# A change to a kernel

A Trainium2 kernel in Tile. Each change is traced through the code before it is run; then its result is given, and at the end why.

## The inputs

From the reference program:

~~~python
D_MODEL = 2048
BATCH = 1
SEQ = 256
DEPTH = 1
MEM_TOKENS = 256
ML_HEADS = 6
ML_DQK = 128
ML_DV = 256
ML_CONV = 4
ML_CHUNK = 64
RET_HEADS = 6
RET_DQK = 128
RET_DV = 256
RET_CHUNK = 64
XA_HEADS = 4
XA_DH = 256
ROPE_BASE = 10000.0
EPS = 1e-6
N_BRANCH = 3
ML_QK = ML_HEADS * ML_DQK
ML_V = ML_HEADS * ML_DV
RET_QK = RET_HEADS * RET_DQK
RET_V = RET_HEADS * RET_DV
XA_W = XA_HEADS * XA_DH
IN_SIZES = (ML_QK, ML_QK, ML_V, ML_V, ML_V, ML_HEADS, ML_HEADS,
            RET_QK, RET_QK, RET_V, RET_V, XA_W, XA_W, N_BRANCH * D_MODEL)
N_IN = sum(IN_SIZES)
kernel_name = "hybrid_mlstm_retention_memxattn_gated"
_drawn_inputs = setup_inputs
def setup_inputs(seed: int = 0) -> dict:
    key = jax.random.key(seed)
    ks = jax.random.split(key, 17)
    f32 = jnp.float32
    def nrm(k, shape, scale):
        return jax.random.normal(k, shape, f32) * scale
    x = nrm(ks[0], (BATCH, SEQ, D_MODEL), 1.0)
    mem = nrm(ks[1], (BATCH, MEM_TOKENS, D_MODEL), 1.0)
    positions = jnp.broadcast_to(jnp.arange(SEQ, dtype=jnp.int32), (BATCH, SEQ))
    ln_g = 1.0 + nrm(ks[2], (DEPTH, D_MODEL), 0.02)
    mem_ln_g = 1.0 + nrm(ks[3], (DEPTH, D_MODEL), 0.02)
    w_in = nrm(ks[4], (DEPTH, D_MODEL, N_IN), D_MODEL ** -0.5)
    f_off = sum(IN_SIZES[:6])
    b_in = nrm(ks[5], (DEPTH, N_IN), 0.01)
    b_in = b_in.at[:, f_off:f_off + ML_HEADS].add(jnp.linspace(3.0, 6.0, ML_HEADS, dtype=f32))
    conv_w = nrm(ks[6], (DEPTH, ML_CONV, 2 * ML_QK), ML_CONV ** -0.5)
    conv_b = nrm(ks[7], (DEPTH, 2 * ML_QK), 0.01)
    ml_hnorm_g = 1.0 + nrm(ks[8], (DEPTH, ML_V), 0.02)
    ret_hnorm_g = 1.0 + nrm(ks[9], (DEPTH, RET_V), 0.02)
    w_mem_kv = nrm(ks[10], (DEPTH, D_MODEL, 2 * XA_W), D_MODEL ** -0.5)
    w_br_ml = nrm(ks[11], (DEPTH, ML_V, D_MODEL), ML_V ** -0.5)
    w_br_ret = nrm(ks[12], (DEPTH, RET_V, D_MODEL), RET_V ** -0.5)
    w_br_xa = nrm(ks[13], (DEPTH, XA_W, D_MODEL), XA_W ** -0.5)
    w_out = nrm(ks[14], (DEPTH, D_MODEL, D_MODEL), D_MODEL ** -0.5)
    final_g = 1.0 + nrm(ks[15], (D_MODEL,), 0.02)
    return {"x": x, "mem": mem, "positions": positions, "ln_g": ln_g, "mem_ln_g": mem_ln_g,
            "w_in": w_in, "b_in": b_in, "conv_w": conv_w, "conv_b": conv_b,
            "ml_hnorm_g": ml_hnorm_g, "ret_hnorm_g": ret_hnorm_g, "w_mem_kv": w_mem_kv,
            "w_br_ml": w_br_ml, "w_br_ret": w_br_ret, "w_br_xa": w_br_xa, "w_out": w_out,
            "final_g": final_g}
def setup_inputs(seed=0):
    import zlib
    import numpy as np
    out = dict(_drawn_inputs(seed))
    spreads = {}
    factors = {'ln_g': 3.907,
     'mem_ln_g': 30.419,
     'conv_b': 64.0,
     'ml_hnorm_g': 200.0,
     'ret_hnorm_g': 135.775,
     'final_g': 20.598}
    for name, (base, spread) in spreads.items():
        noise = np.random.default_rng([zlib.crc32(name.encode()), seed]).standard_normal(out[name].shape)
        drawn = base * np.exp(spread * noise) if base else spread * noise
        out[name] = __import__('jax').numpy.asarray(drawn.astype(out[name].dtype))
    for name, factor in factors.items():
        out[name] = (out[name] * factor).astype(out[name].dtype)
    return out
~~~

## The kernel

This version passes the check below.

~~~python
import numpy as np
from contextlib import ExitStack
import concourse.bass as bass
import concourse.tile as tile
from concourse import mybir
from concourse._compat import with_exitstack
F32 = mybir.dt.float32
F32R = mybir.dt.float32r
I32 = mybir.dt.int32
AF = mybir.ActivationFunctionType
ALU = mybir.AluOpType
AX = mybir.AxisListType
PSUM = bass.MemoryType.PSUM
P = 128
D = 2048
T = 256
NKT = D // P
NML = 6
NXA = 4
EPS = 1e-6
NEG = -1e30
LA = 3
NSPLIT = 4
NRAW = 3
NWARM = 10
CST_W = NKT + 48 + 12 * 3 + 1 + 64 + P + P
def _cols():
    qk, v = 768, 1536
    o_mlq = 0
    o_mlk = o_mlq + qk
    o_mlv = o_mlk + qk
    o_mlo = o_mlv + v
    o_mlz = o_mlo + v
    o_i = o_mlz + v
    o_f = o_i + 6
    o_rq = o_f + 6
    o_rk = o_rq + qk
    o_rv = o_rk + qk
    o_rz = o_rv + v
    o_xq = o_rz + v
    o_xz = o_xq + 1024
    o_g = o_xz + 1024
    def r(a, n):
        return list(range(a, a + n))
    ch = []
    def branch(b, wname):
        order = "g0 g1 g2 g3 b0 b1 b2 b3" if b == 2 else "g0 g1 g2 b0 g3 b1 b2 b3"
        for kind, c in ((x[0], int(x[1])) for x in order.split()):
            if kind == "g":
                ch.append(("g", (b, c), "w_in", r(o_g + 2048 * b + 512 * c, 512)))
            else:
                ch.append(("br", (b, c), wname, r(512 * c, 512)))
    for p in range(2):
        ch.append(("mk", p, "w_mem_kv", r(512 * p, 512)))
        ch.append(("mv", p, "w_mem_kv", r(1024 + 512 * p, 512)))
    for p in range(2):
        ch.append(("xq", p, "w_in", r(o_xq + 512 * p, 512)))
        ch.append(("xz", p, "w_in", r(o_xz + 512 * p, 512)))
        if p == 0:
            ch.append(("if", 0, "w_in", r(o_f, 6) + r(o_i, 6)))
    branch(2, "w_br_xa")
    for p in range(3):
        ch.append(("mqk", p, "w_in", r(o_mlq + 256 * p, 256) + r(o_mlk + 256 * p, 256)))
        ch.append(("mvv", p, "w_in", r(o_mlv + 512 * p, 512)))
        ch.append(("mo", p, "w_in", r(o_mlo + 512 * p, 512)))
        ch.append(("mz", p, "w_in", r(o_mlz + 512 * p, 512)))
    branch(0, "w_br_ml")
    for p in range(3):
        ch.append(("rqk", p, "w_in", r(o_rq + 256 * p, 256) + r(o_rk + 256 * p, 256)))
        ch.append(("rvv", p, "w_in", r(o_rv + 512 * p, 512)))
        ch.append(("rz", p, "w_in", r(o_rz + 512 * p, 512)))
    branch(1, "w_br_ret")
    for c in range(3):
        ch.append(("out", c, "w_out", r(512 * c, 512)))
    for c in range(2):
        ch.append(("fin", c, "w_out", r(1536 + 256 * c, 256)))
    return ch
_ROWS = {"w_in": 2048, "w_mem_kv": 2048, "w_br_xa": 1024, "w_br_ml": 1536, "w_br_ret": 1536, "w_out": 2048}
class Job:
    def __init__(self, gen, deps=()):
        self.gen = gen
        self.deps = [d for d in deps if d is not None]
        self.rest = 0
        self.done = False
    def ready(self):
        return all(d.done for d in self.deps)
    def step(self):
        try:
            self.rest = next(self.gen) or 0
        except StopIteration:
            self.done = True
class Background:
    def __init__(self):
        self.jobs = []
        self.turn = 0
    def add(self, gen, deps=()):
        j = Job(gen, deps)
        self.jobs.append(j)
        return j
    def step(self):
        act = [j for j in self.jobs if j.ready()][:2]
        if not act:
            return
        self.turn += 1
        awake = [j for j in act if not j.rest]
        for j in act:
            j.rest = max(j.rest - 1, 0)
        if not awake:
            return
        j = awake[self.turn % len(awake)]
        j.step()
        if j.done:
            self.jobs.remove(j)
    def finish(self, jobs):
        while any(not j.done for j in jobs):
            self.step()
@with_exitstack
def body(ctx, tc, A, out):
    nc = tc.nc
    V, S, G, PE = nc.vector, nc.scalar, nc.gpsimd, nc.tensor
    sb = ctx.enter_context(tc.tile_pool(name="sb", bufs=1))
    pp = ctx.enter_context(tc.tile_pool(name="pp", bufs=1, space=PSUM))
    ctx.enter_context(tc.manual_schedule())
    names = {}
    def til(tag, shape, dt=F32, bufs=1):
        names[tag] = names.get(tag, 0) + 1
        return sb.tile(shape, dt, tag=tag, name=f"{tag}_{names[tag]}", bufs=bufs)
    def bank(tag="bg", bufs=4):
        names[tag] = names.get(tag, 0) + 1
        return pp.tile([P, 512], F32, tag=tag, name=f"{tag}_{names[tag]}", bufs=bufs)
    def stage(w=512):
        return til("st", [P, 512], bufs=4)[:, :w]
    def f32(ap):
        return ap.bitcast(F32)
    bg = Background()
    jobs = {}
    chunks = _cols()
    stream = []
    wi = 0
    aux = {6: [("ss", "mem", 0, 0)], 7: [("ss", "mem", 1, 1)], 10: [("xT", "x", 0, 0)], 11: [("xT", "x", 1, 1)],
           15: [("ss", "x", 0, 0)], 17: [("ss", "x", 1, 1)]}
    for ci, (kind, idx, wname, cols) in enumerate(chunks):
        if kind == "if":
            stream.append(("if", ci, 0))
            continue
        for kg in range(_ROWS[wname] * len(cols) // (P * D)):
            stream.append(("w", ci, kg, wi))
            wi += 1
    NS = len(stream)
    raws = {}
    halves = {}
    memG = til("memG", [P, NKT])
    S.dma_start(memG, A["mem_ln_g"])
    memraw = til("aTl", [P, NKT, T])
    ones = til("ones", [P, P])
    G.memset(ones, 1.0)
    nhalf = til("nhalf", [P, 4])
    G.memset(nhalf, -0.5)
    S.copy(til("warm", [P, 1]), ones[:, 0:1])
    wps = bank()
    for _ in range(NWARM):
        PE.matmul(wps[:, :P], lhsT=ones, rhs=ones, start=True, stop=True)
    memTh = til("mgd", [P, NKT, T], F32R)
    memTl = til("oT1", [P, NKT, T], F32R)
    scr = til("gs", [P, 12, 256])
    aux_buf = [til("oT2", [P, D]), scr[:, :8, :].rearrange("p a t -> p (a t)")]
    def dma(si):
        e = stream[si]
        t = til("raw", [P, D], bufs=NRAW)
        raws[si] = t
        if e[0] == "w" and e[3] == 6:
            nc.sync.dma_start(cst, A["cst"])
            nc.sync.dma_start(posi, A["positions"])
        if e[0] == "w" and e[3] == 20:
            jobs["trig",] = bg.add(trig_job())
        if e[0] == "w":
            src = A["w"][e[3]]
            if si == 0:
                for k in range(4):
                    nc.sync.dma_start(memraw[:, k, :], A["memT"][:, k, :])
                    nc.sync.dma_start(t[:, k * 512:(k + 1) * 512], src[:, k * 512:(k + 1) * 512])
            elif si < NRAW:
                for k in range(2):
                    kt = 4 * si + 2 * k
                    nc.sync.dma_start(memraw[:, kt:kt + 2, :], A["memT"][:, kt:kt + 2, :])
                    nc.sync.dma_start(t[:, k * 1024:(k + 1) * 1024], src[:, k * 1024:(k + 1) * 1024])
            else:
                nc.sync.dma_start(t, src)
        elif e[0] == "if":
            nc.sync.dma_start(t, A["w_if"])
        if e[0] == "w":
            for x in aux.get(e[3], ()):
                src = A[x[1]][x[2]] if x[0] == "ss" else A["xT"][:, x[2] * D:(x[2] + 1) * D]
                nc.sync.dma_start(aux_buf[x[3]], src)
    for si in range(NRAW):
        dma(si)
    nc.sync.dma_start(memraw[:, 4 * NRAW:, :], A["memT"][:, 4 * NRAW:, :])
    cst = til("cst", [P, CST_W])
    off = [0]
    def part(w):
        off[0] += w
        return cst[:, off[0] - w:off[0]]
    xG, convw, convb = part(NKT), part(48).rearrange("p (b k) -> p b k", k=4), part(12)
    hg = {"ml_hnorm_g": part(12), "ret_hnorm_g": part(12)}
    bif, freq, ident, mask = part(1), part(64), part(P), part(P)
    posi = til("posi", [P, 2], I32)
    dret = [None]
    aTh = til("aTh", [P, NKT, T], F32R)
    aTl = til("aTl", [P, NKT, T], F32R)
    ssq = {n: til("ss_" + n, [P, 2]) for n in ("mem", "x")}
    rms = {n: til("r_" + n, [P, 2]) for n in ("mem", "x")}
    def split_act(h, l, src, g):
        S.activation(h, src, AF.Copy, bias=0.0, scale=g)
        V.scalar_tensor_tensor(l, src, g, f32(h), op0=ALU.mult, op1=ALU.subtract)
    def split_one(wh, wl, raw):
        S.copy(wh, raw)
        V.tensor_tensor(wl, raw, f32(wh), op=ALU.subtract)
    units, extra = [], []
    for si, e in enumerate(stream):
        if e[0] == "w":
            for x in aux.get(e[3], ()):
                extra.extend((x, i) for i in range(4 if x[0] == "xT" else 1))
        for hf in range(2):
            units.append((si, hf))
            if extra:
                units.append(extra.pop(0))
    def split(u):
        si, hf = units[u]
        if isinstance(si, tuple):
            split_aux(si, hf)
            return
        e = stream[si]
        raw = raws[si]
        if e[0] == "w":
            wh = til("wh", [P, 1024], F32R, bufs=NSPLIT)
            wl = til("wl", [P, 1024], F32R, bufs=NSPLIT)
            first = e[1] == 0
            if first:
                for k in range(2):
                    kt = e[2] * 4 + hf * 2 + k
                    split_act(memTh[:, kt, :], memTl[:, kt, :], memraw[:, kt, :], memG[:, kt:kt + 1])
                    a, b = hf * 1024 + k * 512, hf * 1024 + k * 512 + 512
                    split_one(wh[:, k * 512:(k + 1) * 512], wl[:, k * 512:(k + 1) * 512], raw[:, a:b])
            else:
                split_one(wh, wl, raw[:, hf * 1024:(hf + 1) * 1024])
            halves[u] = (wh, wl)
        elif e[0] == "if":
            wh = til("wh", [P, 1024], F32R, bufs=NSPLIT)
            src = raw[:, hf * 1024:(hf + 1) * 1024]
            S.copy(wh, src)
            s3, w3 = (x.rearrange("p (k c) -> p k c", c=P) for x in (src, wh))
            V.tensor_tensor(w3[:, :, 64:102], s3[:, :, 0:38], f32(w3[:, :, 0:38]), op=ALU.subtract)
            halves[u] = (wh, None)
    def split_aux(e, hf):
        raw = aux_buf[e[3]]
        if e[0] == "ss":
            n, tb = e[1], e[2]
            S.activation(raw, raw, AF.Square, accum_out=ssq[n][:, tb:tb + 1])
            if tb == 1:
                V.tensor_scalar(ssq[n], ssq[n], 1.0 / D, EPS, op0=ALU.mult, op1=ALU.add)
                G.tensor_tensor(rms[n], ssq[n], nhalf[:, :2], op=ALU.pow)
        else:
            for k in range(2 * hf, 2 * hf + 2):
                kt = e[2] * 8 + k
                split_act(aTh[:, kt, :], aTl[:, kt, :], raw[:, k * T:(k + 1) * T], xG[:, kt:kt + 1])
    cosT = til("cosT", [P, 2, 64])
    sinT = til("sinT", [P, 2, 64])
    inv2pi = _inv2pi_parts()
    def trig_job():
        posf = til("posf", [P, 2])
        G.tensor_copy(posf, posi)
        ang, a1, a2, pr, fr, acc, it = (
            scr[:, 8 + i // 2, (i % 2) * P:(i % 2 + 1) * P] for i in range(7))
        a1, it = a1.bitcast(F32R), it.bitcast(I32)
        for tb in range(2):
            G.tensor_scalar(ang[:, tb * 64:(tb + 1) * 64], freq, posf[:, tb:tb + 1], None, op0=ALU.mult)
        yield
        yield
        S.copy(a1, ang)
        yield
        G.tensor_tensor(a2, ang, f32(a1), op=ALU.subtract)
        def wrap(x):
            G.tensor_copy(it, x)
            G.tensor_copy(fr, it)
            G.tensor_tensor(x, x, fr, op=ALU.subtract)
        yield
        first = True
        for c in reversed(inv2pi):
            for a in (a2, a1):
                if first:
                    G.tensor_scalar(acc, f32(a), c, None, op0=ALU.mult)
                    wrap(acc)
                    first = False
                else:
                    G.tensor_scalar(pr, f32(a), c, None, op0=ALU.mult)
                    wrap(pr)
                    G.tensor_tensor(acc, acc, pr, op=ALU.add)
                    wrap(acc)
                yield
                yield
        big = 12582912.0
        for dst, off in ((sinT, 0.0), (cosT, 0.25)):
            if off:
                yield
                G.tensor_scalar(acc, acc, off, None, op0=ALU.add)
            G.tensor_scalar(fr, acc, big, None, op0=ALU.add)
            G.tensor_scalar(fr, fr, big, None, op0=ALU.subtract)
            G.tensor_tensor(pr, acc, fr, op=ALU.subtract)
            G.tensor_scalar(pr, pr, 0.49999997, -0.49999997, op0=ALU.min, op1=ALU.max)
            yield
            yield
            S.activation(dst.rearrange("p a b -> p (a b)"), pr, AF.Sin, bias=0.0, scale=6.2831853)
        yield
    MT = til("MT", [P, T], F32R)
    sel = til("sel", [P, NML], F32R)
    cT = til("cT", [P, 2, P])
    enm = til("enm", [P, 2, NML])
    def gate_rows_job(psif):
        rows = iter(range(8))
        R = lambda: scr[:, next(rows), :]
        RT = R()
        G.memset(RT, 0.0)
        rb = bank()
        for tb in range(2):
            dg = stage(128)
            V.tensor_scalar(dg, ident, rms["x"][:, tb:tb + 1], None, op0=ALU.mult)
            PE.matmul(rb[:, tb * P:(tb + 1) * P], lhsT=ones, rhs=dg, start=True, stop=True)
        rbs = R()
        S.copy(rbs, rb[:, :T])
        fi = R()[:38]
        S.copy(fi, psif[64:102, :T])
        V.tensor_tensor(fi, fi, psif[:38, :T], op=ALU.add)
        V.tensor_tensor(fi, fi, rbs[:38], op=ALU.mult)
        V.tensor_scalar(fi, fi, bif[:38, 0:1], None, op0=ALU.add)
        yield
        f = fi[:6]
        ti = R()[:6]
        V.tensor_copy(ti, fi[32:38])
        e = R()[:6]
        V.scalar_tensor_tensor(e, f, -1.0, f, op0=ALU.mult, op1=ALU.max)
        S.activation(e, e, AF.Exp, bias=0.0, scale=-1.0)
        u = R()[:6]
        V.tensor_scalar(u, e, 1.0, None, op0=ALU.add)
        ln = R()[:6]
        S.activation(ln, u, AF.Ln)
        V.tensor_scalar(u, u, 1.0, None, op0=ALU.subtract)
        V.tensor_tensor(e, e, u, op=ALU.subtract)
        yield
        V.tensor_tensor(ln, ln, e, op=ALU.add)
        lf = u
        V.scalar_tensor_tensor(lf, f, 0.0, ln, op0=ALU.min, op1=ALU.subtract)
        b = R()[:6]
        for tb in range(2):
            sl = slice(tb * P, (tb + 1) * P)
            V.tensor_tensor_scan(b[:, sl], ones[:6], lf[:, sl], 0.0, op0=ALU.mult, op1=ALU.add)
        a = RT[:6]
        V.tensor_tensor(a, ti, b, op=ALU.subtract)
        yield
        zero = rbs
        G.memset(zero, 0.0)
        G.tensor_copy(MT, zero)
        V.tensor_tensor(sel, ident[:, 0:6], ident[:, 32:38], op=ALU.add)
        M = zero[:6]
        V.tensor_tensor_scan(M[:, :P], a[:, :P], a[:, :P], 0.0, op0=ALU.max, op1=ALU.max)
        mp = til("mp", [P, 1])[:6]
        V.tensor_tensor(mp, b[:, P - 1:P], M[:, P - 1:P], op=ALU.add)
        V.tensor_tensor_scan(M[:, P:], a[:, P:], a[:, P:], mp, op0=ALU.max, op1=ALU.max)
        V.tensor_scalar(RT[32:38, :P], a[:, :P], b[:, P - 1:P], None, op0=ALU.add)
        V.scalar_tensor_tensor(RT[64:70], b, -1.0, M, op0=ALU.mult, op1=ALU.subtract)
        V.tensor_copy(MT[:6], M)
        V.tensor_tensor(MT[32:38], M, f32(MT[:6]), op=ALU.subtract)
        yield
        ps = bank()
        for tb in range(2):
            PE.transpose(ps[:, tb * P:(tb + 1) * P], RT[:, tb * P:(tb + 1) * P], ident)
        S.copy(cT.rearrange("p a b -> p (a b)"), ps[:, :T])
        S.activation(enm, cT[:, :, 64:70], AF.Exp)
        yield
    tr = {}
    vals = {}
    gz = {}
    outT = {}
    def evac(ps, bias, dst, r):
        V.scalar_tensor_tensor(dst, ps, r, bias, op0=ALU.mult, op1=ALU.add)
    def transposes_job(us, dst, off=0, tbs=(0, 1)):
        yield
        for tb in tbs:
            ps = bank()
            for j in range(4):
                PE.transpose(ps[:, j * P:(j + 1) * P], us[tb][:, j * P:(j + 1) * P], ident)
            S.copy(dst[:, :, off + tb * P:off + (tb + 1) * P], ps.rearrange("p (j t) -> p j t", j=4))
            yield
    def xa_core(h):
        p, hh = divmod(h, 2)
        kT, qT, v, z = tr["k", p], tr["q", p], vals["x", p], gz["x", p]
        ps = bank()
        for tb in range(2):
            for db in range(2):
                PE.matmul(ps[:, tb * T:(tb + 1) * T], lhsT=qT[:, 2 * hh + db, tb * P:(tb + 1) * P],
                          rhs=kT[:, 2 * hh + db, :], start=db == 0, stop=db == 1)
        nm = til("nm", [P, 2], bufs=2)
        sm = til("sm", [P, 2], bufs=2)
        V.tensor_reduce(nm, ps.rearrange("p (a m) -> p a m", a=2), axis=AX.X, op=ALU.max, negate=True)
        V.tensor_scalar(nm, nm, 0.0625, None, op0=ALU.mult)
        pr = til("core", [P, 512], bufs=4)
        for tb in range(2):
            S.activation(pr[:, tb * T:(tb + 1) * T], ps[:, tb * T:(tb + 1) * T], AF.Exp,
                         bias=nm[:, tb:tb + 1], scale=0.0625, accum_out=sm[:, tb:tb + 1])
        V.reciprocal(sm, sm)
        yield
        ps = bank()
        for tb in range(2):
            for mb in range(2):
                c = (tb * 2 + mb) * P
                PE.transpose(ps[:, c:c + P], pr[:, tb * T + mb * P:tb * T + (mb + 1) * P], ident)
        pT = til("core", [P, 512], bufs=4)
        S.copy(pT, ps)
        yield
        ps = bank()
        o = til("core", [P, 512], bufs=4)
        for tb in range(2):
            for mb in range(2):
                c = (tb * 2 + mb) * P
                PE.matmul(ps[:, tb * T:(tb + 1) * T], lhsT=pT[:, c:c + P],
                          rhs=v[:, mb, hh * T:(hh + 1) * T], start=mb == 0, stop=mb == 1)
        for tb in range(2):
            V.scalar_tensor_tensor(o[:, tb * T:(tb + 1) * T], ps[:, tb * T:(tb + 1) * T], sm[:, tb:tb + 1],
                                   z[:, tb, hh * T:(hh + 1) * T], op0=ALU.mult, op1=ALU.mult)
        yield
        yield from out_transposes(o, h, None)
    def out_transposes(o, h, g):
        x = til("tx", [P, 4, 4, 32], bufs=2)
        y = til("ty", [P, 4, 4, 32], bufs=2)
        V.transpose(x.rearrange("p b c i -> p c b i"), o.rearrange("p (c b j) -> p c b j", b=4, j=32))
        yield
        for a in range(4):
            for b in range(4):
                nc.sync.dma_start(y[32 * b:32 * b + 32, a], x[32 * a:32 * a + 32, b])
        yield 4
        for db in range(2):
            k = 2 * h + db
            src = y.rearrange("p a (t d) i -> p d t a i", d=2)[:, db]
            hv, lv = (out_part(n, k)[:, 0].rearrange("p (t a i) -> p t a i", t=2, a=4) for n in "hl")
            if g is None:
                S.copy(hv, src)
                V.tensor_tensor(lv, src, f32(hv), op=ALU.subtract)
            else:
                S.activation(hv, src, AF.Copy, bias=0.0, scale=g[:, k:k + 1])
                for tb in range(2):
                    V.scalar_tensor_tensor(lv[:, tb], src[:, tb], g[:, k:k + 1], f32(hv)[:, tb],
                                           op0=ALU.mult, op1=ALU.subtract)
        yield
    def conv_job(us, p):
        uT = til("q", [P, 4, 260])
        V.memset(uT[:, :, 0:3], 0.0)
        yield from transposes_job(us, uT, off=3)
        y = scr[:, 8:12, :]
        for j in range(4):
            blk = (0 if j < 2 else 6) + 2 * p + j % 2
            V.tensor_scalar(y[:, j, :], uT[:, j, 0:T], convw[:, blk, 0:1], convb[:, blk:blk + 1],
                            op0=ALU.mult, op1=ALU.add)
            for k in range(1, 4):
                V.scalar_tensor_tensor(y[:, j, :], uT[:, j, k:k + T], convw[:, blk, k:k + 1], y[:, j, :],
                                       op0=ALU.mult, op1=ALU.add)
                if k == 1:
                    yield
            yield
        qk = til("k", [P, 4, T], bufs=2)
        S.activation(qk, y, AF.Sigmoid)
        yf, qf = y.rearrange("p a t -> p (a t)"), qk.rearrange("p a t -> p (a t)")
        G.tensor_tensor(qf, qf, yf, op=ALU.mult)
        tr["m", p] = qk
        yield
    def head_norm(ps, h, z, hh, den=None):
        st = til("bst", [P, 2, 6], bufs=2)
        mv = til("bmv", [P, 2, 2], bufs=2)
        o = til("core", [P, 512], bufs=4)
        for tb in range(2):
            V.bn_stats(st[:, tb, :], ps[tb])
            V.bn_aggr(mv[:, tb, :], st[:, tb, :])
        rs = til("rs", [P, 2], bufs=2)
        if den is not None:
            V.reciprocal(den, den)
            V.tensor_tensor(rs, mv[:, :, 1], den, op=ALU.mult)
            V.tensor_tensor(rs, rs, den, op=ALU.mult)
            V.tensor_scalar(rs, rs, EPS, None, op0=ALU.add)
        else:
            V.tensor_scalar(rs, mv[:, :, 1], EPS, None, op0=ALU.add)
        G.tensor_tensor(rs, rs, nhalf[:, :2], op=ALU.pow)
        for tb in range(2):
            V.scalar_tensor_tensor(o[:, tb * T:(tb + 1) * T], ps[tb], mv[:, tb, 0:1],
                                   z[:, tb, hh * T:(hh + 1) * T], op0=ALU.subtract, op1=ALU.mult)
        if den is not None:
            G.tensor_tensor(rs, rs, den, op=ALU.mult)
        yield
        for tb in range(2):
            S.activation(o[:, tb * T:(tb + 1) * T], o[:, tb * T:(tb + 1) * T], AF.Copy, bias=0.0,
                         scale=rs[:, tb:tb + 1])
        return o
    def split_weights(w):
        h, l = til("ph", [P, 3 * P], F32R, bufs=2), til("pl", [P, 3 * P], F32R, bufs=2)
        split_one(h, l, w[:, :3 * P])
        return h, l
    def weighted_values(ps, pw, v, hh):
        vh, vl = v
        n = vh.shape[-1]
        for tb, blocks in ((0, [(0, 0)]), (1, [(1, 0), (2, 1)])):
            for i, (c, s) in enumerate(blocks):
                h, l = (x[:, c * P:(c + 1) * P] for x in pw)
                PE.matmul(ps[tb][:, :n], lhsT=h, rhs=vh[:, s, hh, :], start=i == 0, stop=False)
                PE.matmul(ps[tb][:, :T], lhsT=h, rhs=vl[:, s, hh, :], start=False, stop=False)
                PE.matmul(ps[tb][:, :n], lhsT=l, rhs=vh[:, s, hh, :], start=False, stop=i == len(blocks) - 1)
    def ml_core(h):
        p, hh = divmod(h, 2)
        mb = bank()
        PE.matmul(mb[:, :T], lhsT=sel[:, h:h + 1].to_broadcast([P, P]), rhs=MT, start=True, stop=True)
        dm = til("core", [P, 512], bufs=4)
        V.scalar_tensor_tensor(dm[:, :T].rearrange("p (a t) -> p a t", a=2), mb[:, :T].rearrange("p (a t) -> p a t", a=2),
                               -1.0, mask[:, None, :].to_broadcast([P, 2, P]), op0=ALU.mult, op1=ALU.add)
        dd = til("core", [P, 512], bufs=4)
        S.activation(dd[:, P:2 * P], mb[:, P:T], AF.Exp, bias=cT[:, 0, 32 + h:33 + h], scale=-1.0)
        S.activation(dd[:, 0:P], dm[:, :P], AF.Exp, bias=cT[:, 0, h:h + 1])
        S.activation(dd[:, 2 * P:3 * P], dm[:, P:T], AF.Exp, bias=cT[:, 1, h:h + 1])
        yield
        qk, v, z = tr["m", p], vals["m", p], gz["m", p]
        q, k = qk[:, hh, :], qk[:, 2 + hh, :]
        s = bank()
        PE.matmul(s[:, :T], lhsT=k[:, :P], rhs=q, start=True, stop=True)
        PE.matmul(s[:, T:T + P], lhsT=k[:, P:], rhs=q[:, P:], start=True, stop=True)
        V.scalar_tensor_tensor(dd[:, :3 * P], s[:, :3 * P], float(P) ** -0.5, dd[:, :3 * P],
                               op0=ALU.mult, op1=ALU.mult)
        pw = split_weights(dd)
        yield
        ps = [bank(), bank()]
        weighted_values(ps, pw, v, hh)
        den = til("den", [P, 2], bufs=2)
        for tb in range(2):
            pd = ps[tb][:, T:T + 1]
            V.tensor_tensor(den[:, tb:tb + 1], pd, enm[:, tb, h:h + 1], op=ALU.max)
            V.scalar_tensor_tensor(den[:, tb:tb + 1], pd, -1.0, den[:, tb:tb + 1], op0=ALU.mult, op1=ALU.max)
        o = yield from head_norm([p[:, :T] for p in ps], h, z, hh, den)
        yield
        yield from out_transposes(o, h, hg["ml_hnorm_g"])
    def rope_job(us, p):
        cs = [[t[:, tb, None, :].to_broadcast([P, 8, 64]) for t in (cosT, sinT)] for tb in range(2)]
        rot = []
        for tb in range(2):
            u = us[tb].rearrange("p (g d) -> p g d", d=64)
            a, b = til("core", [P, 512], bufs=4), til("core", [P, 512], bufs=4)
            av, bv = (x.rearrange("p (g d) -> p g d", d=64) for x in (a, b))
            V.tensor_tensor(av, u, cs[tb][0], op=ALU.mult)
            V.tensor_tensor(bv, u, cs[tb][1], op=ALU.mult)
            y = us[tb].rearrange("p (g e d) -> p g e d", e=2, d=64)
            av = a.rearrange("p (g e d) -> p g e d", e=2, d=64)
            bv = b.rearrange("p (g e d) -> p g e d", e=2, d=64)
            V.tensor_tensor(y[:, :, 0, :], av[:, :, 0, :], bv[:, :, 1, :], op=ALU.subtract)
            V.tensor_tensor(y[:, :, 1, :], bv[:, :, 0, :], av[:, :, 1, :], op=ALU.add)
            yield
        qk = til("k", [P, 4, T], bufs=2)
        tr["r", p] = qk
        yield from transposes_job(us, qk)
    def ret_core(h):
        p, hh = divmod(h, 2)
        qk, v, z = tr["r", p], vals["r", p], gz["r", p]
        q, k = qk[:, hh, :], qk[:, 2 + hh, :]
        s = bank()
        PE.matmul(s[:, :T], lhsT=k[:, :P], rhs=q, start=True, stop=True)
        PE.matmul(s[:, T:T + P], lhsT=k[:, P:], rhs=q[:, P:], start=True, stop=True)
        dd = til("core", [P, 512], bufs=4)
        V.tensor_tensor(dd[:, :T], s[:, :T], dret[0][:, h, :], op=ALU.mult)
        V.tensor_tensor(dd[:, T:T + P], s[:, T:T + P], dret[0][:, h, :P], op=ALU.mult)
        pw = split_weights(dd)
        yield
        ps = [bank(), bank()]
        weighted_values(ps, pw, v, hh)
        o = yield from head_norm([p[:, :T] for p in ps], h, z, hh)
        yield
        yield from out_transposes(o, h, hg["ret_hnorm_g"])
    gs = {}
    merged = [None]
    bigy = {}
    st_out = til("ssy", [P, 2, 5])
    sumsq = til("sumsq", [P, 2])
    def silu_into(dst, ps, bias, r, extra=None):
        zu = stage()
        evac(ps, bias, zu, r)
        S.activation(dst, zu, AF.Sigmoid)
        G.tensor_tensor(dst, dst, zu, op=ALU.mult)
        if extra is not None:
            G.tensor_tensor(dst, dst, extra, op=ALU.mult)
    def sigmoid_job(t):
        yield
        S.activation(t, t, AF.Sigmoid)
    def new_outT():
        outT[0], outT[1] = til("oT1", [P, NKT, T], F32R), til("oT2", [P, 8, T], F32R)
    def out_part(x, k, n=1):
        k += 12 * (x == "l")
        return outT[0][:, k:k + n] if k < NKT else outT[1][:, k - NKT:k - NKT + n]
    def merge_job(c):
        yield
        us = [merged[0][:, c, tb, :] for tb in range(2)]
        ps = [bank(), bank()]
        for j in range(4):
            for tb in range(2):
                PE.transpose(ps[j // 2][:, (j % 2) * T + tb * P:(j % 2) * T + (tb + 1) * P],
                             us[tb][:, j * P:(j + 1) * P], ident)
        for i in range(2):
            h = outT["mh"][:, 4 * c + 2 * i:4 * c + 2 * i + 2, :].rearrange("p a t -> p (a t)")
            l = outT["ml"][:, 4 * c + 2 * i:4 * c + 2 * i + 2, :].rearrange("p a t -> p (a t)")
            S.copy(h, ps[i])
            V.tensor_tensor(l, ps[i], f32(h), op=ALU.subtract)
        yield
    core_jobs = {"x": [], "m": [], "r": []}
    mjobs = []
    def finish(ci, ps, bias, tbs=(0, 1)):
        kind, idx, _, _ = chunks[ci]
        r = rms["x"]
        if kind == "mk":
            us = [stage(), stage()]
            for tb in range(2):
                S.activation(us[tb], ps[tb], AF.Copy, bias=0.0, scale=rms["mem"][:, tb:tb + 1])
            tr["k", idx] = til("k", [P, 4, T], bufs=2)
            jobs["k", idx] = bg.add(transposes_job(us, tr["k", idx]))
        elif kind == "mv":
            vals["x", idx] = til("v", [P, 2, 512], bufs=2)
            for tb in range(2):
                S.activation(vals["x", idx][:, tb, :], ps[tb], AF.Copy, bias=0.0,
                             scale=rms["mem"][:, tb:tb + 1])
        elif kind in ("xq", "mqk", "rqk"):
            us = [stage(), stage()]
            for tb in range(2):
                evac(ps[tb], bias, us[tb], r[:, tb:tb + 1])
            if kind == "xq":
                tr["q", idx] = til("q", [P, 4, 260])[:, :, :T]
                jobs["q", idx] = bg.add(transposes_job(us, tr["q", idx]))
            elif kind == "mqk":
                jobs["m", idx] = bg.add(conv_job(us, idx), [jobs["trig",]])
            else:
                jobs["r", idx] = bg.add(rope_job(us, idx))
        elif kind in ("mvv", "rvv"):
            n = kind[0]
            bg.finish(core_jobs[n])
            w = T + 2 if n == "m" else T
            vh, vl = til("v", [P, 2, 2, w], F32R, bufs=2), til("vl", [P, 2, 2, T], F32R)
            vals[n, idx] = vh, vl
            if n == "m":
                G.tensor_copy(vh[:, :, :, T:], ones[:, :8].rearrange("p (a b c) -> p a b c", a=2, b=2))
            for tb in range(2):
                u = stage()
                evac(ps[tb], bias, u, r[:, tb:tb + 1])
                split_one(vh[:, tb, :, :T], vl[:, tb], u.rearrange("p (a d) -> p a d", a=2))
        elif kind == "mo":
            t = til("gz", [P, 2, 512], bufs=2)
            gz["o", idx] = t
            for tb in range(2):
                evac(ps[tb], bias, t[:, tb, :], r[:, tb:tb + 1])
                S.activation(t[:, tb, :], t[:, tb, :], AF.Sigmoid)
        elif kind in ("xz", "mz", "rz"):
            n = kind[0]
            if idx == 0:
                new_outT()
            t = til("gz", [P, 2, 512], bufs=2)
            gz[n, idx] = t
            for tb in range(2):
                silu_into(t[:, tb, :], ps[tb], bias, r[:, tb:tb + 1],
                          gz["o", idx][:, tb, :] if n == "m" else None)
            core, deps = {"x": (xa_core, [("k", idx), ("q", idx)]), "m": (ml_core, [("m", idx), ("rows",)]),
                          "r": (ret_core, [("r", idx)])}[n]
            for hh in range(2):
                core_jobs[n].append(bg.add(core(2 * idx + hh), [jobs[d] for d in deps]))
        elif kind == "g":
            b, c = idx
            if b == 2:
                if c == 0:
                    merged[0] = til("mgd", [P, 4, 2, 512])
                t = merged[0][:, c]
            else:
                if c == 0:
                    if b == 0:
                        bg.finish([jobs["m", i] for i in range(3)])
                        dret[0] = til("q", [P, NML, T])
                        nc.sync.dma_start(dret[0], A["dret"])
                    gs[b] = til("gs", [P, 3, 2, 512])
                t = gs[b][:, c % 3]
            gs[b, c] = t
            for tb in range(2):
                evac(ps[tb], bias, t[:, tb, :], r[:, tb:tb + 1])
            jobs["g", b, c] = bg.add(sigmoid_job(t))
        elif kind == "br":
            b, c = idx
            bg.finish([jobs["g", b, c]])
            m = merged[0]
            t = gs[b, c]
            for tb in range(2):
                V.tensor_tensor(t[:, tb, :], t[:, tb, :], ps[tb], op=ALU.mult)
            if b != 2:
                for tb in range(2):
                    e = G if b == 0 else V
                    e.tensor_tensor(m[:, c, tb, :], m[:, c, tb, :], t[:, tb, :], op=ALU.add)
            if b == 1 and c:
                mjobs.append(bg.add(merge_job(c)))
        else:
            W = len(chunks[ci][3])
            c0 = chunks[ci][3][0]
            n = idx if kind == "out" else 3 + idx
            x, g = bigy["x"], bigy["g"]
            for tb in tbs:
                y = x[:, tb, c0:c0 + W]
                V.tensor_tensor(y, y, ps[tb][:, :W], op=ALU.add)
                S.activation(stage(W), y, AF.Square, accum_out=st_out[:, tb, n:n + 1])
                if n < 4:
                    G.tensor_tensor(y, y, g[:, c0:c0 + W], op=ALU.mult)
                    if n == 3:
                        V.tensor_reduce(sumsq[:, tb:tb + 1], st_out[:, tb, :4], axis=AX.X, op=ALU.add)
                        V.tensor_scalar(sumsq[:, tb:tb + 1], sumsq[:, tb:tb + 1], 1.0 / D, EPS, op0=ALU.mult,
                                        op1=ALU.add)
                    continue
                rr = til("rr", [P, 1], bufs=2)
                V.tensor_scalar(rr, st_out[:, tb, 4:5], 1.0 / D, sumsq[:, tb:tb + 1], op0=ALU.mult, op1=ALU.add)
                G.tensor_tensor(rr, rr, nhalf[:, :1], op=ALU.pow)
                y = x[:, tb]
                for c in (0, 1):
                    V.tensor_scalar(y[:, c * 512:c * 512 + 512], y[:, c * 512:c * 512 + 512], rr, None, op0=ALU.mult)
                V.scalar_tensor_tensor(y[:, c0:], y[:, c0:], rr, g[:, c0:], op0=ALU.mult, op1=ALU.mult)
                S.activation(y[:, 1024:1536], y[:, 1024:1536], AF.Copy, bias=0.0, scale=rr)
                S.activation(y[:, 1536:c0], y[:, 1536:c0], AF.Copy, bias=0.0, scale=rr)
                for c in range(4):
                    q = S if c == 2 else nc.sync
                    q.dma_start(out[tb * P:(tb + 1) * P, c * 512:c * 512 + 512], y[:, c * 512:c * 512 + 512])
    bias_of, psums = {}, {}
    ended, kept = [], []
    nbias = [0]
    def load_bias(ci):
        kind = chunks[ci][0]
        if chunks[ci][2] != "w_in" or kind == "if":
            bias_of[ci] = None
            return
        t = til("bias", [P, 512], bufs=2)
        nc.sync.dma_start(t, bass.AP(tensor=A["bias"].tensor, offset=A["bias"].offset + nbias[0] * 512,
                                     ap=[[0, P], [1, 512]]))
        nbias[0] += 1
        bias_of[ci] = t
    def products(i, u):
        si, hf = units[u]
        e = stream[si]
        ci = e[1]
        kind, idx, wname, cols = chunks[ci]
        wh, wl = halves.pop(u)
        if e[0] == "if":
            if hf == 0:
                psums[ci] = [bank()]
            ps = psums[ci][0]
            for k in range(8):
                kt = hf * 8 + k
                a = wh[:, k * P:(k + 1) * P]
                PE.matmul(ps[:, :T], lhsT=a, rhs=aTh[:, kt, :], start=kt == 0, stop=False)
                PE.matmul(ps[:, :T], lhsT=a, rhs=aTl[:, kt, :], start=False, stop=kt == NKT - 1)
            if hf == 1:
                jobs["rows",] = bg.add(gate_rows_job(ps))
            return
        nk = _ROWS[wname] // P
        W = len(cols)
        nu = 1024 // W
        k0 = (e[2] * 2 + hf) * nu
        if k0 == 0:
            if wname.startswith("w_br"):
                bg.finish(core_jobs[{"w_br_xa": "x", "w_br_ml": "m", "w_br_ret": "r"}[wname]])
            psums[ci] = [bank("d0", 2), bank("d1", 2)]
            if kind == "br" and idx == (1, 1):
                outT["mh"] = til("aTh", [P, NKT, T], F32R)
                outT["ml"] = til("aTl", [P, NKT, T], F32R)
                mjobs.append(bg.add(merge_job(0)))
        if kind == "out" and idx == 0 and k0 == 8:
            bigy["x"] = til("oT1", [P, 2, D])
            bigy["g"] = til("oT2", [P, D])
            for tb in range(2):
                nc.sync.dma_start(bigy["x"][:, tb], A["x"][tb])
            nc.sync.dma_start(bigy["g"], bass.AP(tensor=A["final_g"].tensor, offset=A["final_g"].offset,
                                                 ap=[[0, P], [1, D]]))
        if kind == "out" and idx == 0 and k0 % 4 == 0:
            bg.finish([mjobs[k0 // 4]])
        if wname == "w_mem_kv":
            sh, sl = memTh, memTl
        elif wname == "w_in":
            sh, sl = aTh, aTl
        elif wname == "w_out":
            sh, sl = outT["mh"], outT["ml"]
        else:
            sh = sl = None
        def run(kts, tbs):
            for kt, a, b in kts:
                for tb in tbs:
                    ps = psums[ci][tb][:, :W]
                    t = slice(tb * P, (tb + 1) * P)
                    if sh is None:
                        h, l = out_part("h", kt)[:, 0, t], out_part("l", kt)[:, 0, t]
                    else:
                        h, l = sh[:, kt, t], sl[:, kt, t]
                    PE.matmul(ps, lhsT=h, rhs=a, start=kt == 0, stop=False)
                    PE.matmul(ps, lhsT=h, rhs=b, start=False, stop=False)
                    PE.matmul(ps, lhsT=l, rhs=a, start=False, stop=kt == nk - 1)
        kts = [(k0 + k, wh[:, k * W:(k + 1) * W], wl[:, k * W:(k + 1) * W]) for k in range(nu)]
        if (kind, idx) == ("fin", 1):
            kept.extend(kts)
            run(kts, [0])
            if k0 + nu == nk:
                finish(ci, psums[ci], None, [0])
                run(kept, [1])
                finish(ci, psums.pop(ci), None, [1])
            return
        run(kts, [0, 1])
        if k0 + nu == nk:
            ended.append((i + (6 if ci == 0 else 1), ci))
    last_unit = {}
    for u, (si, hf) in enumerate(units):
        last_unit[si] = u
    dense = [u for u, (si, hf) in enumerate(units) if not isinstance(si, tuple)]
    next_dma, nsplit = NRAW, 0
    for i, u in enumerate(dense):
        upto = dense[min(i + LA, len(dense) - 1)]
        while nsplit <= upto:
            split(nsplit)
            nsplit += 1
            while next_dma < NS and last_unit[next_dma - NRAW] < nsplit:
                e = stream[next_dma]
                if e[0] == "w" and e[2] == 0:
                    load_bias(e[1])
                dma(next_dma)
                next_dma += 1
        products(i, u)
        while ended and ended[0][0] <= i:
            ci = ended.pop(0)[1]
            finish(ci, psums.pop(ci), bias_of.get(ci))
        bg.step()
    bg.finish(bg.jobs)
def _inv2pi_parts():
    from fractions import Fraction
    pi = Fraction(314159265358979323846264338327950288419716939937510582097494459230781640628620899,
                  10 ** 80)
    x = 1 / (2 * pi)
    parts, shift = [], 14
    for i in range(5):
        sc = 2 ** shift
        c = Fraction(int(x * sc), sc)
        parts.append(float(c))
        x -= c
        shift += 12
    return parts
def _host(inputs):
    a = {k: np.asarray(v) for k, v in inputs.items()}
    d = {}
    mats = {"w_in": a["w_in"][0], "w_mem_kv": a["w_mem_kv"][0], "w_br_xa": a["w_br_xa"][0],
            "w_br_ml": a["w_br_ml"][0], "w_br_ret": a["w_br_ret"][0], "w_out": a["w_out"][0]}
    tiles, bias = [], []
    for kind, idx, wname, cols in _cols():
        w = mats[wname]
        if kind == "if":
            z = np.zeros((D, P), np.float32)
            z[:, 0:6] = w[:, cols[:6]]
            z[:, 32:38] = w[:, cols[6:]]
            d["w_if"] = z.reshape(NKT, P, P).transpose(1, 0, 2).reshape(P, D)
            b = np.zeros((P, 1), np.float32)
            b[0:6, 0] = a["b_in"][0][cols[:6]]
            b[32:38, 0] = a["b_in"][0][cols[6:]]
            d["b_if"] = b
            continue
        n = len(cols)
        t = w[:, cols].reshape(-1, D // n, P, n).transpose(0, 2, 1, 3).reshape(-1, P, D)
        tiles.append(t)
        if wname == "w_in":
            bias.append(a["b_in"][0][cols])
    d["w"] = np.concatenate(tiles, 0)
    d["bias"] = np.stack(bias, 0)
    def cols_first(v):
        return v.reshape(-1, P).T
    for n in ("x", "mem"):
        t = a[n][0]
        d[n] = t.reshape(2, P, D)
        tt = t.T.reshape(NKT, P, T).transpose(1, 0, 2)
        d[n + "T"] = tt.reshape(P, NKT * T) if n == "x" else tt
    d["mem_ln_g"] = cols_first(a["mem_ln_g"][0])
    d["final_g"] = a["final_g"]
    d["positions"] = a["positions"].reshape(2, P).T
    s, t = np.arange(P)[:, None], np.arange(T)[None, :]
    m = np.where(s <= t[:, :P], 0.0, NEG).astype(np.float32)
    lg = np.log(1.0 - 2.0 ** (-5.0 - np.arange(6))).astype(np.float32).astype(np.float64)
    d["dret"] = np.where(s[:, None] <= t[None], np.exp((t - s)[:, None, :] * lg[None, :, None]) * P ** -0.5,
                         0.0).astype(np.float32)
    freq = (10000.0 ** (-np.arange(64) / 64.0)).astype(np.float32)
    d["cst"] = np.concatenate(
        [cols_first(a["ln_g"][0]), a["conv_w"][0].T.reshape(12, P, 4).transpose(1, 0, 2).reshape(P, 48),
         cols_first(a["conv_b"][0]), cols_first(a["ml_hnorm_g"][0]), cols_first(a["ret_hnorm_g"][0]),
         d.pop("b_if"), np.tile(freq, (P, 1)), np.eye(P, dtype=np.float32), m], 1)
    return {k: np.ascontiguousarray(v) for k, v in d.items()}
def _build(host):
    import concourse.bacc as bacc
    nc = bacc.Bacc("TRN2", target_bir_lowering=False, num_devices=1, dynamic_dma_scratch_size=1024)
    A, arrays = {}, {}
    for n, v in host.items():
        arrays[f"in_{n}_dram"] = v
        A[n] = nc.dram_tensor(f"in_{n}_dram", v.shape, mybir.dt.from_np(v.dtype), kind="ExternalInput").ap()
    out = nc.dram_tensor("out_0_dram", (1, T, D), F32, kind="ExternalOutput").ap()
    with tile.TileContext(nc) as tc:
        body(tc, A, out[0])
    return nc, arrays
def kernel(**inputs):
    from concourse.bass_utils import run_bass_kernel_spmd
    nc, arrays = _build(_host(inputs))
    r = run_bass_kernel_spmd(nc, [arrays], core_ids=[0])
    return r.results[0]["out_0_dram"]
~~~

## The check

Each version is built for the chip and then run in the instruction-level simulator with its race detector on. The run must end, and the outputs must be finite and agree with the reference within bounds. A version can fail by a data race, a semaphore race, a deadlock, NaN or inf, wrong values, a read of memory that it has not written, or a refusal by the build. The simulator fills memory that was never written with NaN and refuses most reads of bytes that still belong to an earlier tile. Tile gives a tile its slot at its first write; tiles of one tag take their slots in the order in which the code first writes them, while other ready work may be reordered; a deadlock over slots is found when the kernel is built.

## Change 1, to the kernel above

~~~diff
--- before.py
+++ after.py
@@ -77,11 +77,12 @@
     return ch
 _ROWS = {"w_in": 2048, "w_mem_kv": 2048, "w_br_xa": 1024, "w_br_ml": 1536, "w_br_ret": 1536, "w_out": 2048}
 class Job:
-    def __init__(self, gen, deps=()):
+    def __init__(self, gen, deps=(), late=False):
         self.gen = gen
+        self.late = late
         self.deps = [d for d in deps if d is not None]
+        self.done = False
         self.rest = 0
-        self.done = False
     def ready(self):
         return all(d.done for d in self.deps)
     def step(self):
@@ -93,12 +94,12 @@
     def __init__(self):
         self.jobs = []
         self.turn = 0
-    def add(self, gen, deps=()):
-        j = Job(gen, deps)
+    def add(self, gen, deps=(), late=False):
+        j = Job(gen, deps, late)
         self.jobs.append(j)
         return j
     def step(self):
-        act = [j for j in self.jobs if j.ready()][:2]
+        act = sorted((j for j in self.jobs if j.ready()), key=lambda j: j.late)[:2]
         if not act:
             return
         self.turn += 1
@@ -119,6 +120,7 @@
     nc = tc.nc
     V, S, G, PE = nc.vector, nc.scalar, nc.gpsimd, nc.tensor
     sb = ctx.enter_context(tc.tile_pool(name="sb", bufs=1))
+    dr = ctx.enter_context(tc.tile_pool(name="dr", bufs=1, space=bass.MemoryType.DRAM))
     pp = ctx.enter_context(tc.tile_pool(name="pp", bufs=1, space=PSUM))
     ctx.enter_context(tc.manual_schedule())
     names = {}
@@ -172,7 +174,7 @@
             nc.sync.dma_start(cst, A["cst"])
             nc.sync.dma_start(posi, A["positions"])
         if e[0] == "w" and e[3] == 20:
-            jobs["trig",] = bg.add(trig_job())
+            jobs["trig",] = bg.add(trig_job(), late=True)
         if e[0] == "w":
             src = A["w"][e[3]]
             if si == 0:
@@ -382,14 +384,26 @@
     outT = {}
     def evac(ps, bias, dst, r):
         V.scalar_tensor_tensor(dst, ps, r, bias, op0=ALU.mult, op1=ALU.add)
-    def transposes_job(us, dst, off=0, tbs=(0, 1)):
-        yield
-        for tb in tbs:
-            ps = bank()
-            for j in range(4):
-                PE.transpose(ps[:, j * P:(j + 1) * P], us[tb][:, j * P:(j + 1) * P], ident)
-            S.copy(dst[:, :, off + tb * P:off + (tb + 1) * P], ps.rearrange("p (j t) -> p j t", j=4))
-            yield
+    def swapped(us):
+        n = len(us)
+        x, y = (til(t, [P, 8 * P], bufs=2)[:, :4 * n * P].rearrange("p (a c) -> p a c", a=4) for t in ("tx", "ty"))
+        d = dr.tile([4, 32, 4, n * P], F32, tag=f"td{n}", name=f"td{n}_{names['tx']}", bufs=2)
+        for u in range(n):
+            V.transpose(x[:, :, u * P:(u + 1) * P].rearrange("p b (c i) -> p c b i", i=32),
+                        us[u].rearrange("p (c b j) -> p c b j", b=4, j=32))
+        yield
+        for a in range(4):
+            nc.sync.dma_start(d.rearrange("b j a c -> a j b c")[a], x[32 * a:32 * a + 32])
+        yield 2
+        nc.sync.dma_start(y.rearrange("p a c -> p (a c)"), d.rearrange("b j a c -> (b j) (a c)"))
+        yield 2
+        return y
+    def transposes_job(us, dst, off=0):
+        yield
+        y = yield from swapped(us)
+        S.copy(dst[:, :, off:off + T].rearrange("p g (t a i) -> p g t a i", a=4, i=32),
+               y.rearrange("p a (t g i) -> p g t a i", t=2, i=32))
+        yield
     def xa_core(h):
         p, hh = divmod(h, 2)
         kT, qT, v, z = tr["k", p], tr["q", p], vals["x", p], gz["x", p]
@@ -429,17 +443,10 @@
         yield
         yield from out_transposes(o, h, None)
     def out_transposes(o, h, g):
-        x = til("tx", [P, 4, 4, 32], bufs=2)
-        y = til("ty", [P, 4, 4, 32], bufs=2)
-        V.transpose(x.rearrange("p b c i -> p c b i"), o.rearrange("p (c b j) -> p c b j", b=4, j=32))
-        yield
-        for a in range(4):
-            for b in range(4):
-                nc.sync.dma_start(y[32 * b:32 * b + 32, a], x[32 * a:32 * a + 32, b])
-        yield 4
+        y = yield from swapped([o])
         for db in range(2):
             k = 2 * h + db
-            src = y.rearrange("p a (t d) i -> p d t a i", d=2)[:, db]
+            src = y.rearrange("p a (t d i) -> p d t a i", t=2, d=2)[:, db]
             hv, lv = (out_part(n, k)[:, 0].rearrange("p (t a i) -> p t a i", t=2, a=4) for n in "hl")
             if g is None:
                 S.copy(hv, src)
@@ -599,6 +606,16 @@
     def merge_job(c):
         yield
         us = [merged[0][:, c, tb, :] for tb in range(2)]
+        if c < 3:
+            y = yield from swapped(us)
+            for tb in range(2):
+                src = y.rearrange("p a (t g i) -> p t g a i", t=2, i=32)[:, tb]
+                h, l = (outT[n][:, 4 * c:4 * c + 4, tb * P:(tb + 1) * P].rearrange("p g (a i) -> p g a i", i=32)
+                        for n in ("mh", "ml"))
+                S.copy(h, src)
+                V.tensor_tensor(l, src, f32(h), op=ALU.subtract)
+            yield
+            return
         ps = [bank(), bank()]
         for j in range(4):
             for tb in range(2):
~~~

### Trace

1. Hunks in order.
 - `Job`/`Background` gain `late`; `step` sorts ready jobs by it before taking two.
 - A DRAM pool `dr` opens.
 - `trig_job` becomes late.
 - `transposes_job` loses its PE transposes and `bank()` and uses the new `swapped`. That touches tags `tx`/`ty` (now [P,1024], 2 slots) and DRAM tags `td1`/`td2` (`bufs=2`).
 - `out_transposes` uses `swapped([o])`; its 16 SBUF-to-SBUF DMAs go.
 - `merge_job` uses `swapped` for c < 3.

2. Indices of `swapped`. `V.transpose` swaps 32x32 blocks, so x[32a+j, b, 128u+32c+i] = us[u][32a+i, 128c+32b+j]. The four DMAs write d[b, j, a, ...] from x[32a+j, b, ...]. The last DMA reads d as "(b j) (a c)". So y[32b+j, a, 128u+32c+i] = us[u][32a+i, 128c+32b+j]. The partition is the feature within block c, and the token is 128u+32a+i. Trips: a=0 fills d[:, :, 0], a=2 fills d[:, :, 2], a=3 fills the last part. All 4·32·4·n·128 elements are written before the read.

3. Consumers. `transposes_job` writes dst[p, g, off+128t+32a+i] from y[p, a, 128t+32g+i], which is us[t][32a+i, 128g+p]: right. For the convolution, off=3 fills columns 3 to 258, the memset fills 0 to 2, and the last read is `uT[:, j, 3:259]`: covered. `out_transposes` has n=1, c = 2t+d, so src[p, t, a, i] is token 32a+i of block (t, d); it lands at 128t+32a+i, as before. In `merge_job`, src for tb is [p, g, a, i] and goes to row 4c+g, column 128tb+32a+i: right. Values hold.

4. Operand ranks. `V.transpose` has three free dims per side, as the old call had. The merge's `V.tensor_tensor` is split by tb, leaving g, a, i: three, within the three 3-D patterns that the Trainium skill's page on DVE scalar operands names for tensor_tensor. The `S.copy` in `transposes_job` has g, t, a, i. The source strides are 32, 128, 256, 1, and no neighbours merge, so four free dims remain. Is that legal on ScalarE? The Trainium skill's SBUF page describes an operand as a start address plus step/count pairs in a 4-D tensor layout, with partitions counted apart. Four free dims fit that, but no page gives the ACTIVATE layout itself. This stays a risk, not a finding.

5. Space. `tx` and `ty` grow from 8192 to 16384 bytes together, so the total is needed.
 - Six 16384-byte totals (aTl, mgd, oT1, aTh, wh, wl): 98304.
 - gs 12288, oT2 8192, raw 24576: 143360.
 - st 8192, core 8192, tx 8192, ty 8192: 176128.
 - q 6144 (dret), k 8192, ph and pl 6144: 196608.
 - v 8256, vl 4096, gz 8192, bias 4096: 221248.
 - Small tiles at 32-byte padding, led by cst 1696, cosT/sinT 1024, MT 1024, cT 1024, ones 512: about 6336.
 
 The sum is 227584. trn2 has 229376 bytes per partition, and `dynamic_dma_scratch_size=1024` leaves 228352 if it is bytes per partition. It fits by at most 768 bytes. The old total of 219392 already exceeds 208 KiB, which supports that reading of the scratch. The margin is thin.

6. Ordering through DRAM. The Trainium skill's DMA page says two DMAs on one queue are not ordered and a reader must wait for the writer's semaphore. Here `d` is a `dr.tile`, so its four writes and its read are tracked accesses on which Tile places semaphores. The x write, the DMA reads of x, the y write and the `S.copy` are tracked likewise. This closes on `d = dr.tile(...)`.

7. DMA shapes. The source is x[32a:32a+32], [32, 4, 128n], with partitions in dim 0. The DRAM side is j, b, c with contiguous c. The load's destination is all 128 partitions with one contiguous row, since y has width exactly 4·n·128. No SBUF side steps partitions in a later dim.

8. Slots: can a third `swapped` start while two are unfinished? `act` holds two jobs, and a resting job keeps its place, so normally at most two are in flight and two slots suffice. Displacement needs an older job to become ready while a newer one sits between its V.transpose and its last read of `y`. Two displacing jobs would then jam SP. The older waiting jobs are cores behind q, conv or rope jobs. q0 finishes in about ten steps, near xz0's own finish; core0 and core1 then precede q1 in the list. conv0 takes about twenty steps, and mqk1 comes 32 units after mqk0; core0 is ready before conv1 is added. rope0 is similarly short. No double displacement appears.

9. `q` has one slot: q1's copy waits for xa cores 0 and 1 to read q0. Those reads are each core's first step, and both cores are ahead of q1 in the job list. That closes.

10. Does a late `trig` strand something? conv0 depends on it, and `scr[:, 8:12]` is shared, so the dependency still guards those bytes. If conv0 is held up, its two `st` tiles stay held, mqk1 adds two, and mvv1 would need a fifth; but `bg.finish(core_jobs[n])` runs first in that branch and drives trig, conv0 and the cores to the end. The temporaries of mvv0 and mz0 use the other two slots and free them. `gs` is rewritten only after `bg.finish([jobs["m", i] ...])`, which implies trig is done. `cosT`/`sinT` are first read by rope, later still.

11. `us` lifetimes: stage tiles are read by `V.transpose` in the second step of `transposes_job`; they are freed as early as before. Fewer banks are used, so PSUM pressure falls.

12. Merge. `outT["mh"]` is created when b1 starts, after the last gate chunk g3 has been multiplied, and takes the `aTh` slot at its first write. merge 0 reads merged[:, 0], whose adds are emitted at b0's finish, earlier. `bg.finish([mjobs[k0 // 4]])` finishes each merge before its rows are used; rests only cost steps. c=3 keeps the PE path.

13. Weighing. No certain fault was found. The riskiest new access is the DRAM bounce, closed by `d = dr.tile(...)`. The remaining doubts are both build refusals: the four-dim ScalarE copy and the thin margin. A slot deadlock ranks behind them. The forecast is a pass.

Verdict before the run: it passes the check (chance of passing: 70 in 100).

### Result

The version deadlocked.

~~~text
DeadlockException: Deadlock detected!
Tile bias_20_4421 (needed by I-4422, InstDMACopy from kernel.py::756) is waiting for a slot of tag 'bias' of pool 'sb' (bufs=2); all of that tag's slots are held by bias_18_4005, bias_19_4225.
If the tiles on a line above must be live at the same time, raise bufs= for their tag or give some of them another tag.
  line 925, in kernel: nc, arrays = _build(_host(inputs))
  line 920, in _build: with tile.TileContext(nc) as tc:
~~~

## Trying a fix

`bias_20` is the bias of `mz` 2; `bias_18` and `bias_19` are those of `mvv` 2 and `mo` 2. In one loop turn `load_bias` puts the `bias_20` DMA on `nc.sync`, then `finish` of `mvv` 2 calls `bg.finish(core_jobs[n])` before the `evac` that frees `bias_18`. DMAs of `swapped` issued there stand behind `bias_20` on SP, while V needs their `y` before that `evac`: a cycle. The `yield 2` pair and extra step in `swapped` set it off: `conv_job` alone goes from 13 turns to 19, so `conv` 1 likely overruns `mz` 1, and a core's second DMA stage misses the 16 turns to `mvv` 2. A repair must issue each bias load after the `finish` that releases its slot; `bufs=3` needs 2048 bytes against at most 768. The `rvv` and `rqk` pairing shares the slip.

~~~diff
--- before.py
+++ after.py
@@ -834,4 +834,5 @@
     dense = [u for u, (si, hf) in enumerate(units) if not isinstance(si, tuple)]
     next_dma, nsplit = NRAW, 0
+    due = []
     for i, u in enumerate(dense):
         upto = dense[min(i + LA, len(dense) - 1)]
@@ -842,5 +843,5 @@
                 e = stream[next_dma]
                 if e[0] == "w" and e[2] == 0:
-                    load_bias(e[1])
+                    due.append(e[1])
                 dma(next_dma)
                 next_dma += 1
@@ -849,4 +850,6 @@
             ci = ended.pop(0)[1]
             finish(ci, psums.pop(ci), bias_of.get(ci))
+        while due:
+            load_bias(due.pop(0))
         bg.step()
     bg.finish(bg.jobs)
~~~

Every bias load now follows the `finish` calls of its turn, so the `evac` that frees its slot, and the core DMAs before it, are already issued. The load still comes eight units before its chunk begins. No tile is added, so the margin stays. The remaining risks are a backlog that makes another tag, such as `st` or `tx`, jam in the retention or merge part, and the unproven DRAM bounce. Both weigh less than the closed cycle. Chance of passing: 76 in 100.

The patched version passed the check.

The run confirms that moving the bias loads behind `finish` removes the deadlock and that no second fault stood behind it; the pacing counts were not measured, and the patched version was not run on a chip. One count is off: "extra step in `swapped`" is one for a core, but `conv_job` gains two, 13 to 15, plus four rests. The patch cures the fault, the `rqk` loads included. The try's "must" is too strong: draining the cores before the turn's bias load would break the same cycle. A bias load gives up its place ahead of the weight DMA of its turn and of the DMAs that `finish` issues or drains there.

## Why change 1 failed

The deciding rule, from the code and the message, is two slots under program order per engine: a DMA that waits for a slot must be issued after whatever the release of that slot depends on in the same queue. The original had the unsafe order too; pacing protected it. Its `conv` job fitted the 16 turns before the cores were added, and a core issued all its DMAs in one step, its sixth, where `swapped` now spreads them over two.

On a chip. The build stops while the instructions are being ordered, so no program exists and nothing reaches a chip.

The trace in hindsight. Step 10 went wrong: "`bg.finish(core_jobs[n])` runs first in that branch and drives trig, conv0 and the cores to the end" was taken as a safeguard. That drain emits sync DMAs while an earlier sync DMA may already wait for a slot freed only after the drain. Step 12's "rests only cost steps" rests on the same thought, but of the merges, where it was said, it holds: no bias is loaded once they begin. Step 8 tested the slots of `tx` and `ty` alone, and step 5 met `bias` only as 4096 bytes; no step asked when `load_bias` runs. Step 13 then ranked a slot deadlock behind two doubts, the four-dim copy and the thin margin, that the patched version shares and passed with.

The printed loop shows it: in the failing version `load_bias(e[1])` stands before `products(i, u)` and `finish(...)`, `til("bias", [P, 512], bufs=2)` gives two slots, and the yields of `swapped` can be counted against 8 units per chunk.

To carry over. When background work on an in-order DMA queue gains steps or rests, recount whether it is emitted before each prefetch on that queue whose slot is freed only behind a forced drain of that work, or issue the prefetch after the drain.
